# Expert-gate table build: the two weight parts of odd batches summed by the matmul, with the matching vector-engine step changed

A Trainium2 kernel in raw Bass, reviewed for correctness before it was run.

## The reference

~~~python
import jax
import jax.numpy as jnp
from jax import lax
import numpy as np
D_MODEL = 1024
BATCH = 1
SEQ = 256
DEPTH = 2
HGRN_HEADS = 4
HGRN_DIM = 128
HGRN_WIDTH = HGRN_HEADS * HGRN_DIM
RET_HEADS = 4
RET_DIM = 128
RET_WIDTH = RET_HEADS * RET_DIM
SWA_Q_HEADS = 8
SWA_KV_HEADS = 2
SWA_DIM = 64
SWA_Q_WIDTH = SWA_Q_HEADS * SWA_DIM
SWA_KV_WIDTH = SWA_KV_HEADS * SWA_DIM
WINDOW = 128
SWA_BLOCK = 128
N_BRANCHES = 3
CHUNK = 64
ROPE_THETA = 10000.0
N_MEM = 256
X_HEADS = 4
X_DIM = D_MODEL // X_HEADS
PEER_HEADS = 8
PEER_N_KEYS = 128
PEER_N_EXPERTS = PEER_N_KEYS * PEER_N_KEYS
PEER_TOPK = 16
PEER_QDIM = 256
PEER_HALF = PEER_QDIM // 2
PEER_TOK_BLOCK = 128
EPS = 1e-6
NEG_BIG = -1e30
TINY = 1e-30
IN_SIZES = (HGRN_WIDTH,) * 4 + (RET_WIDTH,) * 4 + (SWA_Q_WIDTH, SWA_KV_WIDTH, SWA_KV_WIDTH, N_BRANCHES * D_MODEL)
IN_COLS = int(sum(IN_SIZES))
IN_SPLITS = tuple(int(c) for c in np.cumsum(IN_SIZES)[:-1])
kernel_name = 'hybrid_hgrn2_retnet_swa_peer'
def rmsnorm(x, g):
    xf = x.astype(jnp.float32)
    y = xf * lax.rsqrt(jnp.mean(xf * xf, axis=-1, keepdims=True) + EPS)
    if g is not None:
        y = y * g.astype(jnp.float32)
    return y.astype(x.dtype)
def rope(a, pos, inv_freq):
    ang = pos.astype(jnp.float32)[:, :, None, None] * inv_freq
    cos, sin = jnp.cos(ang), jnp.sin(ang)
    a1, a2 = jnp.split(a.astype(jnp.float32), 2, axis=-1)
    return jnp.concatenate([a1 * cos - a2 * sin, a2 * cos + a1 * sin], axis=-1).astype(a.dtype)
def split_heads(a, n):
    return a.reshape(a.shape[0], a.shape[1], n, -1)
def bhtd(a):
    return jnp.swapaxes(a, 1, 2)
def to_chunks(a):
    b, h, t, d = a.shape
    return jnp.moveaxis(a.reshape(b, h, t // CHUNK, CHUNK, d), 2, 0)
def from_chunks(a):
    n, b, h, c, d = a.shape
    return jnp.moveaxis(a, 0, 2).reshape(b, h, n * c, d)
def hgrn2_chunkwise(q, k, v, log_f):
    f32 = jnp.float32
    b, h, t, dk = q.shape
    dv = v.shape[-1]
    causal = jnp.tril(jnp.ones((CHUNK, CHUNK), dtype=bool))[:, :, None]
    def step(state, inp):
        qc, kc, vc, gc = inp
        cum = jnp.cumsum(gc, axis=2)
        o_inter = jnp.einsum('bhtk,bhkv->bhtv', qc * jnp.exp(cum), state)
        rel = jnp.where(causal, cum[:, :, :, None, :] - cum[:, :, None, :, :], NEG_BIG)
        scores = jnp.einsum('bhtk,bhsk,bhtsk->bhts', qc, kc, jnp.exp(rel))
        o = o_inter + jnp.einsum('bhts,bhsv->bhtv', scores, vc)
        last = cum[:, :, -1:, :]
        state = jnp.exp(last[:, :, 0, :, None]) * state + jnp.einsum('bhsk,bhsv->bhkv', kc * jnp.exp(last - cum), vc)
        return state, o
    s0 = jnp.zeros((b, h, dk, dv), f32)
    xs = tuple(to_chunks(a.astype(f32)) for a in (q, k, v, log_f))
    _, o = lax.scan(step, s0, xs)
    return from_chunks(o).astype(q.dtype)
def retention_chunkwise(q, k, v, log_gamma):
    f32 = jnp.float32
    b, h, t, dk = q.shape
    dv = v.shape[-1]
    idx = jnp.arange(CHUNK, dtype=f32)
    rel = idx[:, None] - idx[None, :]
    decay = jnp.exp(jnp.where(rel >= 0, log_gamma[:, None, None] * rel, NEG_BIG))
    q_decay = jnp.exp(log_gamma[:, None] * (idx + 1.0))[:, :, None]
    k_decay = jnp.exp(log_gamma[:, None] * (CHUNK - 1.0 - idx))[:, :, None]
    c_decay = jnp.exp(log_gamma * CHUNK)[:, None, None]
    def step(state, inp):
        qc, kc, vc = inp
        o_inter = jnp.einsum('bhtk,bhkv->bhtv', qc, state) * q_decay
        scores = jnp.einsum('bhtk,bhsk->bhts', qc, kc) * decay
        o = o_inter + jnp.einsum('bhts,bhsv->bhtv', scores, vc)
        state = c_decay * state + jnp.einsum('bhsk,bhsv->bhkv', kc * k_decay, vc)
        return state, o
    s0 = jnp.zeros((b, h, dk, dv), f32)
    xs = tuple(to_chunks(a.astype(f32)) for a in (q, k, v))
    _, o = lax.scan(step, s0, xs)
    return from_chunks(o).astype(q.dtype)
def swa_sink_attention(q, k, v, sinks):
    f32 = jnp.float32
    b, hq, t, dh = q.shape
    hkv = k.shape[1]
    g = hq // hkv
    nb = t // SWA_BLOCK
    qb = q.reshape(b, hkv, g, nb, SWA_BLOCK, dh)
    def band(a):
        ab = a.reshape(b, hkv, nb, SWA_BLOCK, dh)
        prev = jnp.pad(ab, ((0, 0), (0, 0), (1, 0), (0, 0), (0, 0)))[:, :, :-1]
        return jnp.concatenate([prev, ab], axis=3)
    kw, vw = band(k), band(v)
    s = jnp.einsum('bhgnqd,bhnkd->bhgnqk', qb, kw).astype(f32) * (dh ** -0.5)
    qi = jnp.arange(SWA_BLOCK)[:, None] + SWA_BLOCK
    ki = jnp.arange(2 * SWA_BLOCK)[None, :]
    rel = qi - ki
    in_window = (rel >= 0) & (rel < WINDOW)
    has_prev = (jnp.arange(nb) > 0)[:, None, None] | (ki >= SWA_BLOCK)[None]
    s = jnp.where(in_window[None] & has_prev, s, NEG_BIG)
    sink = sinks.astype(f32).reshape(1, hkv, g, 1, 1, 1)
    m = jnp.maximum(jnp.max(s, axis=-1, keepdims=True), sink)
    p = jnp.exp(s - m)
    denom = jnp.sum(p, axis=-1, keepdims=True) + jnp.exp(sink - m)
    o = jnp.einsum('bhgnqk,bhnkd->bhgnqd', p / denom, vw.astype(f32))
    return o.reshape(b, hq, t, dh).astype(q.dtype)
def memory_cross_attention(h, m, wq, wk, wv, wo):
    b, t, d = h.shape
    nm = m.shape[1]
    q = (h @ wq).reshape(b, t, X_HEADS, X_DIM)
    k = (m @ wk).reshape(b, nm, X_HEADS, X_DIM)
    v = (m @ wv).reshape(b, nm, X_HEADS, X_DIM)
    s = jnp.einsum('bthd,bmhd->bhtm', q, k).astype(jnp.float32) * (X_DIM ** -0.5)
    p = jax.nn.softmax(s, axis=-1)
    o = jnp.einsum('bhtm,bmhd->bthd', p, v.astype(jnp.float32)).reshape(b, t, d).astype(h.dtype)
    return o @ wo
def peer_ffn(h, wq, sub_keys, u_tab, v_tab):
    f32 = jnp.float32
    b, t, d = h.shape
    q = (h @ wq).reshape(b, t, PEER_HEADS, 2, PEER_HALF)
    s = jnp.einsum('bthpd,phnd->bthpn', q, sub_keys).astype(f32)
    sv, si = lax.top_k(s, PEER_TOPK)
    cand = (sv[..., 0, :, None] + sv[..., 1, None, :]).reshape(b, t, PEER_HEADS, PEER_TOPK * PEER_TOPK)
    cv, ci = lax.top_k(cand, PEER_TOPK)
    e1 = jnp.take_along_axis(si[..., 0, :], ci // PEER_TOPK, axis=-1)
    e2 = jnp.take_along_axis(si[..., 1, :], ci % PEER_TOPK, axis=-1)
    n_blk = (b * t) // PEER_TOK_BLOCK
    n_sel = PEER_HEADS * PEER_TOPK
    idx = (e1 * PEER_N_KEYS + e2).reshape(n_blk, PEER_TOK_BLOCK, n_sel)
    gate = jax.nn.softmax(cv, axis=-1).reshape(n_blk, PEER_TOK_BLOCK, n_sel)
    hb = h.reshape(n_blk, PEER_TOK_BLOCK, d)
    def block(args):
        hh, ii, gg = args
        act = jax.nn.gelu(jnp.einsum('td,ted->te', hh, u_tab[ii]).astype(f32), approximate=False)
        return jnp.einsum('te,ted->td', gg * act, v_tab[ii].astype(f32)).astype(hh.dtype)
    return lax.map(block, (hb, idx, gate)).reshape(b, t, d)
def setup_inputs(seed: int = 0) -> dict:
    key = jax.random.key(seed)
    ks = jax.random.split(key, 24)
    f32 = jnp.float32
    nrm = lambda k, shape, scale: jax.random.normal(k, shape, f32) * scale
    gain = lambda k, shape: 1.0 + 0.02 * jax.random.normal(k, shape, f32)
    offset = jax.random.randint(ks[2], (BATCH, 1), 0, 4096, dtype=jnp.int32)
    positions = offset + jnp.arange(SEQ, dtype=jnp.int32)[None, :]
    return {
        'x': nrm(ks[0], (BATCH, SEQ, D_MODEL), 1.0),
        'mem': nrm(ks[1], (BATCH, N_MEM, D_MODEL), 1.0),
        'positions': positions,
        'ln_mix': gain(ks[3], (DEPTH, D_MODEL)),
        'w_in': nrm(ks[4], (DEPTH, D_MODEL, IN_COLS), D_MODEL ** -0.5),
        'lb_param': nrm(ks[5], (DEPTH, HGRN_WIDTH), 1.0),
        'hgrn_norm': gain(ks[6], (DEPTH, HGRN_WIDTH)),
        'swa_sinks': nrm(ks[7], (DEPTH, SWA_Q_HEADS), 0.5),
        'w_br_hgrn': nrm(ks[8], (DEPTH, HGRN_WIDTH, D_MODEL), HGRN_WIDTH ** -0.5),
        'w_br_ret': nrm(ks[9], (DEPTH, RET_WIDTH, D_MODEL), RET_WIDTH ** -0.5),
        'w_br_swa': nrm(ks[10], (DEPTH, SWA_Q_WIDTH, D_MODEL), SWA_Q_WIDTH ** -0.5),
        'w_out': nrm(ks[11], (DEPTH, D_MODEL, D_MODEL), D_MODEL ** -0.5),
        'ln_xq': gain(ks[12], (DEPTH, D_MODEL)),
        'ln_xkv': gain(ks[13], (DEPTH, D_MODEL)),
        'w_xq': nrm(ks[14], (DEPTH, D_MODEL, D_MODEL), D_MODEL ** -0.5),
        'w_xk': nrm(ks[15], (DEPTH, D_MODEL, D_MODEL), D_MODEL ** -0.5),
        'w_xv': nrm(ks[16], (DEPTH, D_MODEL, D_MODEL), D_MODEL ** -0.5),
        'w_xo': nrm(ks[17], (DEPTH, D_MODEL, D_MODEL), D_MODEL ** -0.5),
        'ln_ffn': gain(ks[18], (DEPTH, D_MODEL)),
        'peer_wq': nrm(ks[19], (DEPTH, D_MODEL, PEER_HEADS * PEER_QDIM), D_MODEL ** -0.5),
        'peer_keys': nrm(ks[20], (DEPTH, 2, PEER_HEADS, PEER_N_KEYS, PEER_HALF), PEER_HALF ** -0.5),
        'peer_u': nrm(ks[21], (DEPTH, PEER_N_EXPERTS, D_MODEL), D_MODEL ** -0.5),
        'peer_v': nrm(ks[22], (DEPTH, PEER_N_EXPERTS, D_MODEL), PEER_HEADS ** -0.5),
        'ln_final': gain(ks[23], (D_MODEL,)),
    }
def reference(x, mem, positions, ln_mix, w_in, lb_param, hgrn_norm, swa_sinks, w_br_hgrn, w_br_ret, w_br_swa, w_out, ln_xq, ln_xkv, w_xq, w_xk, w_xv, w_xo, ln_ffn, peer_wq, peer_keys, peer_u, peer_v, ln_final):
    f32 = jnp.float32
    b, t, d = x.shape
    swa_inv_freq = ROPE_THETA ** (-jnp.arange(0, SWA_DIM, 2, dtype=f32) / SWA_DIM)
    ret_inv_freq = ROPE_THETA ** (-jnp.linspace(0.0, 1.0, RET_DIM // 2, dtype=f32))
    log_gamma = jnp.log(1.0 - 2.0 ** (-5.0 - jnp.arange(RET_HEADS, dtype=f32)))
    lb_sm = jax.nn.softmax(lb_param.astype(f32), axis=0)
    lower = jnp.cumsum(lb_sm, axis=0) - lb_sm[0]
    for l in range(DEPTH):
        h = rmsnorm(x, ln_mix[l])
        (hq, hf, hi, hg, rq, rk, rv, rg, sq, sk, sv, gate_logits) = jnp.split(h @ w_in[l], IN_SPLITS, axis=-1)
        lb = lower[l]
        z = hf.astype(f32)
        f_gate = lb + (1.0 - lb) * jax.nn.sigmoid(z)
        log_f = jnp.log(jnp.maximum(f_gate, TINY))
        k_in = (1.0 - lb) * jax.nn.sigmoid(-z)
        qa = bhtd(split_heads(jax.nn.silu(hq), HGRN_HEADS)) * (HGRN_DIM ** -0.5)
        oa = hgrn2_chunkwise(qa, bhtd(split_heads(k_in, HGRN_HEADS)), bhtd(split_heads(hi, HGRN_HEADS)), bhtd(split_heads(log_f, HGRN_HEADS)))
        oa = rmsnorm(bhtd(oa).reshape(b, t, HGRN_WIDTH), hgrn_norm[l]) * jax.nn.silu(hg)
        y_a = oa @ w_br_hgrn[l]
        qb = bhtd(rope(split_heads(rq, RET_HEADS), positions, ret_inv_freq))
        kb = bhtd(rope(split_heads(rk, RET_HEADS), positions, ret_inv_freq)) * (RET_DIM ** -0.5)
        ob = retention_chunkwise(qb, kb, bhtd(split_heads(rv, RET_HEADS)), log_gamma)
        ob = rmsnorm(bhtd(ob), None).reshape(b, t, RET_WIDTH) * jax.nn.silu(rg)
        y_b = ob @ w_br_ret[l]
        qc = bhtd(rope(split_heads(sq, SWA_Q_HEADS), positions, swa_inv_freq))
        kc = bhtd(rope(split_heads(sk, SWA_KV_HEADS), positions, swa_inv_freq))
        oc = swa_sink_attention(qc, kc, bhtd(split_heads(sv, SWA_KV_HEADS)), swa_sinks[l])
        y_c = bhtd(oc).reshape(b, t, SWA_Q_WIDTH) @ w_br_swa[l]
        gates = jax.nn.sigmoid(gate_logits.reshape(b, t, N_BRANCHES, d))
        mixed = gates[:, :, 0] * y_a + gates[:, :, 1] * y_b + gates[:, :, 2] * y_c
        x = x + mixed @ w_out[l]
        x = x + memory_cross_attention(rmsnorm(x, ln_xq[l]), rmsnorm(mem, ln_xkv[l]), w_xq[l], w_xk[l], w_xv[l], w_xo[l])
        x = x + peer_ffn(rmsnorm(x, ln_ffn[l]), peer_wq[l], peer_keys[l], peer_u[l], peer_v[l])
    return rmsnorm(x, ln_final)
_drawn_inputs = setup_inputs
def setup_inputs(seed=0):
    import zlib
    import numpy as np
    out = dict(_drawn_inputs(seed))
    spreads = {}
    factors = {'swa_sinks': 4.165, 'ln_xq': 3.651, 'ln_xkv': 3.042, 'ln_final': 2.904}
    for name, (base, spread) in spreads.items():
        noise = np.random.default_rng([zlib.crc32(name.encode()), seed]).standard_normal(out[name].shape)
        drawn = base * np.exp(spread * noise) if base else spread * noise
        out[name] = jnp.asarray(drawn.astype(out[name].dtype))
    for name, factor in factors.items():
        out[name] = (out[name] * factor).astype(out[name].dtype)
    return out
~~~

## The kernel before

This version passed the check below.

Parts that the change does not touch are left out, as marked.

~~~python
from contextlib import ExitStack
import numpy as np
import concourse.bass as bass
from concourse import mybir
ALU = mybir.AluOpType
ACT = mybir.ActivationFunctionType
AX = mybir.AxisListType
F32 = mybir.dt.float32
F32R = mybir.dt.float32r
BF16 = mybir.dt.bfloat16
I32 = mybir.dt.int32
U32 = mybir.dt.uint32
P = 128
D = 1024
KC = D // P
T = 256
NT = T // P
DEPTH = 2
EPS = 1e-6
TINY = 1e-30
NEG_BIG = -1e30
HEADS = 4
SWA_DIM = 64
N_MEM = 256
XH = 4
PH = 8
TOPK = 16
NK = 128
SLOTS = 4
AHEAD = 96
BATCH = 4
CHUNK = 16
CHUNKS = T // CHUNK
BATCHES = T // BATCH
GB = 8
PURE = 9
MIXED = 2
ALONE = PURE * SLOTS + 2
WOVEN = 28
TURN = 2 * AHEAD - NK
G_RQ, G_RK, G_RV, G_RG, G_SQ, G_SKV, G_HF, G_HQ, G_HI, G_HG = range(10)
G_GATE = 10
G_BR0, G_LATE, G_BR1, G_BR2 = 15, 16, 17, 18
G_BR = (G_BR0, G_BR1, G_BR2)
G_OUT, G_XK, G_XQ, G_XV, G_XO = 19, 21, 23, 25, 27
G_WQ = 29
G_AHEAD = 33
G_MAIN = G_AHEAD + AHEAD // SLOTS
N_MAIN = (NK - AHEAD) // 2
G_TAIL = G_MAIN + N_MAIN
N_TAIL = AHEAD // SLOTS
GROUPS = G_TAIL + N_TAIL
T_RQ, T_RV, T_RG, T_SQ, T_SKV, T_HF, T_HQ, T_HI, T_HG, T_GATE = 0, 8, 12, 16, 20, 24, 28, 32, 36, 40
T_LATE = 64
T_BR = (60, 68, 72)
T_OUT, T_XK, T_XQ, T_XV, T_XO, T_WQ, TILES = 76, 84, 92, 100, 108, 116, 132
P_RV, P_SV, P_HI, P_XV, PAIRS = 0, 2, 3, 5, 9
SQUARES = KC + KC + KC // 2
GATES_OF = (0, KC, 2 * KC)
LEVELS = (0, 1, 2, 4, 8, 16, 32, 64, 128)
def lay_constants():
# ... lines 62 to 66 left out
    freq = np.stack([np.tile(ret, 2), np.tile(swa, 4)], 1)
# ... lines 68 to 94 left out
def build(nc, a):
    ctx = ExitStack()
    with ctx:
        def sb(name, shape, dt=F32):
            return ctx.enter_context(nc.sbuf_tensor(name, shape, dt))
        sems = {}
        def sem(name):
            if name not in sems:
                sems[name] = ctx.enter_context(nc.semaphore(name))
# ... lines 104 to 109 left out
        with nc.sbuf_tensor("o_r", [P, 6144], F32R) as o_r:
# ... lines 111 to 135 left out
        with nc.sbuf_tensor("arena_r", [P, 27392], F32R) as arena_r:
# ... lines 137 to 225 left out
        bank = ctx.enter_context(nc.psum_tensor("banks", [P, 8, 512], F32))
# ... lines 227 to 239 left out
        def tile_out(n):
            return bank[:, 4 + n % 2, 0:T]
        def table_out(parity):
            return pview(6 - 4 * parity, 2, "p (t u b) -> p t u b", t=BATCH, u=2)
        def batches_of(q):
# ... lines 245 to 256 left out
        def _(sp):
# ... lines 258 to 274 left out
            for l in range(DEPTH):
                def gate_tile(j, parity):
                    sp.wait_ge(sem("multiplied"), l * NK + j * GB - GB)
                    sp.dma_start(gate_tiles[:, parity], a["gates"][:, :, bass.ds(j * GB, GB), :].rearrange("c p b t -> p c b t")
                                 ).then_inc(sem(f"gate{parity}_loaded"), 16)
                def refills(g, slots=range(SLOTS)):
                    for s in slots:
                        refill(l * GROUPS + g, s)
                with sp.Fori(1, G_MAIN + 1) as g:
                    refills(g)
                for parity in range(2):
                    sp.wait_ge(sem(f"gates_kept{parity}"), l * 128 + 144)
                sp.dma_start(gate_tiles[:, 0], a["gates"][:, :, 0:GB, :].rearrange("c p b t -> p c b t")
                             ).then_inc(sem("gate0_loaded"), 16)
# ... lines 289 to 318 left out
        N_CONST = 4 * 16
# ... lines 320 to 330 left out
        def _(pe):
            pe.wait_ge(sem("setup_dve"), 1)
            for n in range(24):
                pe.matmul(bank[:, 1, :], zeros[:, :], bc(zeros[:, :], 1, 4), start=True, stop=True)
            pe.sem_inc(sem("spread"), 2)
            for s in range(SLOTS):
                pe.sem_inc(sem(f"slot{s}_used"), 1)
            def rms_sums(src, chunks, ready, at, out):
                pe.wait_ge(ready, at)
                for k in range(chunks):
                    m = pe.matmul(out, ones[:, :], src[:, k, :], start=(k == 0), stop=(k == chunks - 1))
                return m
            def rms_pairs(at, b=6):
                for k in range(KC):
# ... lines 345 to 354 left out
            def folded_sum(n):
                pe.wait_ge(sem("tiles_folded"), n + 1)
                pe.matmul(bank[:, 6, 0:T], ones[:, :], square[:, 0, :], start=True, stop=True).then_inc(sem("summed"), 1)
            for l in range(DEPTH):
                def ev(name, n=1, per=1):
# ... lines 360 to 368 left out
                def product3(out, lhs, rhs, first, last):
                    pe.matmul(out, lhs[0], rhs[0], start=first, stop=False)
                    pe.matmul(out, lhs[0], rhs[1], start=False, stop=False)
                    return pe.matmul(out, lhs[1], rhs[0], start=False, stop=last)
                def weights(s, k):
                    return [w[:, s, k * P:(k + 1) * P] for w in (w_hi, w_lo)]
                def feature_tile(g, s, n, src, norm=None, pairs=None, parts=None):
                    wait_tile(g, s)
# ... lines 377 to 386 left out
                def token_pair(g, s, n, src):
                    wait_tile(g, s)
                    wait_tile(g, s + 1)
                    for t in range(NT):
                        bank_free(n + t)
                        for k in range(KC):
                            m = product3(tile_out(t).rearrange("p (a n) -> p a n", a=2),
                                         [v[:, k, t * P:(t + 1) * P] for v in src],
                                         [w[:, s:s + 2, k * P:(k + 1) * P] for w in (w_hi, w_lo)], k == 0, k == KC - 1)
                        m.then_inc(sem("token_half") if t == 0 else sem(f"slot{s}_used"), 1)
                def token_group(g, n, src):
                    for s in (0, 2):
# ... lines 399 to 407 left out
                for t in range(2 * SLOTS):
                    feature_tile(G_RQ + t // SLOTS, t % SLOTS, T_RQ + t, u_r, parts=None if t else "u_ready")
                    if t == 0:
                        folded_pairs(l)
# ... lines 412 to 415 left out
                for n, src in enumerate((rq, rk)):
                    for j in range(2):
                        m = pe.matmul(bank[:, 2 * n + j, :], rot[:, 0, :], src[:, 2 * j:2 * j + 2, :],
                                      start=True, stop=True)
                    m.then_inc(sem("ret_rotated"), 1)
                token_group(G_RV, T_RV, hr)
                group(G_RG, T_RG, feature_tile, hr)
                ev("ret_roped")
                for hd in range(HEADS):
                    pe.matmul(bank[:, hd, 0:2 * P], rk[:, hd, 0:P], rq[:, hd, :], start=True, stop=True)
                    m = pe.matmul(bank[:, hd, 2 * P:3 * P], rk[:, hd, P:T], rq[:, hd, P:T], start=True, stop=True)
                m.then_inc(sem("ret_scored"), 1)
                group(G_SQ, T_SQ, feature_tile, hr)
# ... lines 429 to 432 left out
                def weighted(values, out0):
                    for hd in range(HEADS):
                        o = pview(out0, 2, "p (h t) -> p h t", h=HEADS)[:, hd, :]
                        v = values[:, :, hd * P:(hd + 1) * P]
                        pe.matmul(o[:, 0:P], v[:, 0, :], st[:, hd, 0:P], start=True, stop=True)
                        pe.matmul(o[:, P:T], v[:, 0, :], st[:, hd, P:2 * P], start=True, stop=False)
                        m = pe.matmul(o[:, P:T], v[:, 1, :], st[:, hd, 2 * P:3 * P], start=False, stop=True)
                    return m
                ev("ret_decayed")
                weighted(rv, 6).then_inc(sem("ret_summed"), 1)
                all_free(T_HF)
                for j in range(2):
                    pe.matmul(bank[:, j, :], rot[:, 1, :], wqk[:, 2 * j:2 * j + 2, :], start=True, stop=True)
                pe.matmul(bank[:, 2, 0:T], rot[:, 1, :], wqk[:, 4, :], start=True, stop=True
                          ).then_inc(sem("win_rotated"), 1)
                group(G_HF, T_HF, feature_tile, hr)
                ev("win_roped")
                ev("ret_squared")
                for j in range(2):
                    m = pe.matmul(bank[:, j, :], ones[:, :], rtmp[:, 2 * j:2 * j + 2, :], start=True, stop=True)
                m.then_inc(sem("ret_normsum"), 1)
                group(G_HQ, T_HQ, feature_tile, hr)
                def window_scores(half):
                    p0 = half * SWA_DIM
                    for j in range(4):
                        q = wqk[p0:p0 + SWA_DIM, j, :]
                        k = wqk[p0:p0 + SWA_DIM, 4, :]
                        pe.matmul(bank[:, j, 0:P], q[:, 0:P], k[:, 0:P], start=True, stop=True)
                        m = pe.matmul(bank[:, j, P:3 * P], q[:, P:T], k, start=True, stop=True)
                    m.then_inc(sem("win_scored"), 1)
                def window_turn(half):
# ... lines 464 to 468 left out
                def window_values(half):
# ... lines 470 to 472 left out
                    for j in range(4):
                        v = wv[:, :, p0:p0 + SWA_DIM]
                        pe.matmul(o[p0:p0 + SWA_DIM, j, 0:P], v[:, 0, :], wpt[:, j, 0:P], start=True, stop=True)
                        pe.matmul(o[p0:p0 + SWA_DIM, j, P:T], v[:, 0, :], wpt[:, j, P:2 * P], start=True, stop=False)
                        m = pe.matmul(o[p0:p0 + SWA_DIM, j, P:T], v[:, 1, :], wpt[:, j, 2 * P:3 * P],
                                      start=False, stop=True)
                    m.then_inc(sem("win_summed"), 1)
                ev("ret_rooted")
# ... lines 481 to 498 left out
                def level(i, left=left, right=right):
                    ev("level_ready", i + 1, 9)
                    for j in range(HEADS * NT):
                        m = pe.matmul(pview(0, 2, "p (j t) -> p j t", j=8)[:, j, :], left[:, j * P:(j + 1) * P],
                                      right[:, j * P:(j + 1) * P], start=True, stop=True)
                    m.then_inc(sem("level_scored"), 1)
                def level_across():
                    ev("level_ready", 9, 9)
                    for hd in range(HEADS):
                        m = pe.matmul(bank[:, 2, hd * P:(hd + 1) * P], left[:, hd * T:hd * T + P],
                                      right[:, hd * T + P:(hd + 1) * T], start=True, stop=True)
                    m.then_inc(sem("level_scored"), 1)
                level(0, kin, qin)
                for q in range(12):
                    feature_tile(G_GATE + 2 + q // SLOTS, q % SLOTS, T_GATE + 8 + q, hr)
                    if q % 3:
                        i = q // 3 * 2 + q % 3
                        if i < 8:
                            level(i)
                        else:
                            level_across()
                def branch_group(b):
# ... lines 521 to 541 left out
                with pe.Fori(0, 2) as i:
                    for s in range(SLOTS):
                        feature_tile(G_OUT + i, s, T_OUT + i * SLOTS + s, hr, pairs=None if s else "mixed_low")
                all_free(T_XK)
                ev("mn_low", KC, KC)
# ... lines 547 to 581 left out
                with pe.Fori(0, 2) as i:
                    for s in range(SLOTS):
                        feature_tile(G_XO + i, s, T_XO + i * SLOTS + s, xo_r, pairs=None if s else "xo_low")
                def key_scores(i, r):
                    pe.wait_ge(sem("bank_free"), l * TILES + T_WQ + (i * 2 + r + 1) * SLOTS + 2)
                    pe.wait_ge(sem("keys_out"), l * 4 + i * 2 + r + 1)
                    for t in range(NT):
                        for k in range(SLOTS):
                            m = pe.matmul(bank[:, 2 * r + t, k * P:(k + 1) * P],
                                          pq[:, r * SLOTS + k, t * P:(t + 1) * P],
                                          keys[:, bass.ds((i * 2 + r) * SLOTS + k, 1), :].rearrange("p a n -> p (a n)"),
                                          start=True, stop=True)
                    m.then_inc(sem("keys_scored"), 1)
                ev("keys_loaded", 16, 16)
                settle()
                for i in range(2):
                    for r in range(2):
                        for k in range(SLOTS):
                            first = (i, r) == (0, 0)
                            feature_tile(G_WQ + i * 2 + r, k, T_WQ + (i * 2 + r) * SLOTS + k, v_r if first else hr,
                                         norm=2 if (i, r, k) == (0, 1, 0) else None, parts="v_ready" if first and k == 0 else None)
                            if first and k == 0:
                                folded_sum(l * 2 + 1)
                            if (r, k) == (1, 1):
                                key_scores(i, 0)
                    key_scores(i, 1)
                def up(g, s, b, parity):
                    wait_tile(g, s)
                    pe.wait_ge(sem("up_free"), l * NK + b + 1)
                    for k in range(KC):
                        m = product3(tile_out(parity), weights(s, k), [v[:, k, :] for v in hr], k == 0, k == KC - 1)
                    m.then_inc(sem(f"slot{s}_used"), 1)
                def up_group(i):
                    for s in range(SLOTS):
                        up(G_AHEAD + i, s, i * SLOTS + s, s)
                settle()
                with pe.Fori(0, PURE) as i:
                    up_group(i)
                def selection_turn(t):
                    ev("selected", t + 1, NT)
                    for n in range(3):
                        m = pe.transpose(bank[:, t, n * P:(n + 1) * P], sel[:, t, n, :], ident[:, :])
                    m.then_inc(sem("sel_turned"), 1)
                ev("keys_out", 6, 4)
                for t in range(NT):
                    up(G_AHEAD + PURE, t, PURE * SLOTS + t, t)
                for t in range(NT):
                    selection_turn(t)
                def spread(j, parity):
                    pe.wait_ge(sem("hot_ready"), l * BATCHES + j + 1)
                    pe.wait_ge(sem("spread_free"), l * BATCHES + j + 1)
                    for t in range(BATCH):
                        m = pe.matmul(table_out(parity)[:, t, :, :], one1[:, parity, t, :], one2[:, parity, t, :, :],
                                      start=True, stop=True)
                    m.then_inc(sem("spread"), 1)
                settle()
                for i in range(MIXED):
                    for q in range(WOVEN):
                        for j in batches_of(q):
                            spread(i * (BATCHES // MIXED) + j, j % 2)
                        up(G_AHEAD + PURE + (q + 2) // SLOTS + i * (WOVEN // SLOTS), (q + 2) % SLOTS,
                           ALONE + q + i * WOVEN, q)
                for q in range(ALONE + MIXED * WOVEN, AHEAD):
                    up(G_AHEAD + q // SLOTS, q % SLOTS, q, q)
                ev("sel_turned_out", 2, 2)
                ev("spread_free", BATCHES + 2, BATCHES)
                for b in range(4):
                    pe.matmul(bank[:, b, :], zeros[:, :], bc(zeros[:, :], 1, 4), start=True, stop=True)
                def down(g, s, n, parity):
                    wait_tile(g, s)
                    pe.wait_ge(sem("gated"), l * NK + n + 1)
                    for t in range(NT):
                        for u, v in ((0, 0), (1, 0), (0, 1)):
                            for half in range(2):
                                m = pe.matmul(bank[:, 2 * t + half, :], gated_r[v][:, parity, t * P:(t + 1) * P],
                                              (w_hi, w_lo)[u][:, s, half * 512:(half + 1) * 512],
                                              start=False, stop=True, skip_group_check=True)
                        m.then_inc(sem(f"slot{s}_used") if t else sem("down_half"), 1)
                settle()
                with pe.Fori(0, N_MAIN) as i:
                    for r in range(2):
                        up(G_MAIN + i, 2 * r, AHEAD + i * 2 + r, r)
                        down(G_MAIN + i, 2 * r + 1, i * 2 + r, r)
                settle()
                with pe.Fori(0, N_TAIL) as i:
                    for s in range(SLOTS):
                        down(G_TAIL + i, s, NK - AHEAD + i * SLOTS + s, s % 2)
                pe.wait_ge(sem("up_free"), l * NK + NK + 2)
                for t in range(NT):
                    for k in range(KC):
                        if k % 4 == 0:
                            ev(f"y_out{t}{k // 4}")
                        m = pe.transpose(bank[:, 4 + k // 2, (k % 2) * T + t * P:(k % 2) * T + (t + 1) * P],
                                         y_rows[:, t, k * P:(k + 1) * P], ident[:, :])
                        if t and k % 2:
                            m.then_inc(sem("y_turned"), 1)
            rms_pairs(DEPTH * SQUARES, 0)
        @block.scalar
        def _(act):
# ... lines 681 to 686 left out
            act.sem_inc(sem("keys_read"), 2)
            act.sem_inc(sem("spread_free"), 2)
            for parity in range(2):
                act.sem_inc(sem(f"gates_kept{parity}"), 16)
            act.wait_ge(sem("lb_shifted"), 1)
            act.activation(lbp, lower_all[:, :, :], ACT.Exp).then_inc(sem("lb_exp"), 1)
# ... lines 693 to 713 left out
            for l in range(DEPTH):
# ... lines 715 to 752 left out
                def by_feature(dst):
                    return lambda n: dst[:, bass.ds(n, 1), :]
                def evac_pair(g, s, pair, dst, cols=2 * P):
                    ev("token_half", pair + 1, PAIRS)
# ... lines 757 to 849 left out
                for q in range(12):
                    if q % 3 != 1:
                        level_exp(q // 3 * 2 + (2 if q % 3 else 1))
                    gate_out(8 + q)
                copied(T_BR[0])
# ... lines 855 to 858 left out
                def gates_on(g0, n):
                    return act.activation(gates[:, g0:g0 + n, :], gates[:, g0:g0 + n, :], ACT.Sigmoid)
                gates_on(GATES_OF[0], KC).then_inc(sem("gates_ready"), 1)
                scores_across()
# ... lines 863 to 887 left out
                def square_of(k, n):
                    act.wait_ge(sem("bank_free"), l * TILES + n + k + 3)
                    act.activation(square[:, k, :] if k else fold, x[:, k, :], ACT.Square).then_inc(sem("squared"), 1)
                for k in range(KC):
                    if k < SLOTS:
# ... lines 893 to 936 left out
                for i in range(2):
# ... lines 938 to 948 left out
                    scores_out(1)
                def gelu(g, s, parity, slot):
                    used(act, l * GROUPS + g, s)
                    act.activation(actv[:, slot, :] if isinstance(slot, int) else
                                   actv[:, bass.ds(slot, 1), :].rearrange("p a t -> p (a t)"),
                                   tile_out(parity), ACT.Gelu).then_inc(sem("up_free"), 1)
                    high_part(l * GROUPS + g + 1, s)
                def gelu_group(i):
# ... lines 957 to 970 left out
                ev("keys_read", 6, 4)
                def spread_out(j, parity, chunk, at):
                    act.wait_ge(sem("spread"), l * BATCHES + j + 3)
                    act.activation(chunk[:, :, at:at + BATCH], table_out(parity).rearrange("p t u b -> p u b t")[:, 0], ACT.Copy
                                   ).then_inc(sem("table_high"), 1)
                per_chunk = CHUNK // BATCH
                def keep_chunk(i, c):
                    act.wait_ge(sem("spread_free"), l * BATCHES + i * (BATCHES // MIXED) + (c + 1) * per_chunk + 2)
                    act.dma_start(a["gates"][bass.ds(i * (CHUNKS // MIXED) + c, 1)].rearrange("c p b t -> (c p) b t"),
                                  stage[:, c % 2]).then_inc(sem(f"gates_kept{c % 2}"), 16)
# ... lines 981 to 994 left out
                for q in range(ALONE + MIXED * WOVEN, AHEAD):
                    gelu(G_AHEAD + q // SLOTS, q % SLOTS, q, q)
                def gated_high(m, parity):
                    act.wait_ge(sem("multiplied"), l * NK + m + 1)
                    act.activation(gated_r[0][:, parity, :], product, ACT.Copy
# ... lines 1000 to 1039 left out
        def _(dve):
# ... lines 1041 to 1106 left out
            for l in range(DEPTH):
# ... lines 1108 to 1129 left out
                def angle(n, dst, quarter):
# ... lines 1131 to 1137 left out
                    dve.tensor_scalar(dst[:, n, :], red_p, -pi, None, ALU.max).then_inc(sem("angles"), 1)
                    ev("angles", 2 * n + (1 if quarter == 0 else 2), 4)
                def scaled_evac(g, s, dst):
                    used(dve, l * GROUPS + g, s)
# ... lines 1142 to 1180 left out
                def rope(dst, rotated, tmp, n, tiles):
                    link(dve.tensor_tensor(tmp, rotated, bc(sinb[:, n, :], 1, tiles), ALU.mult))
                    link(dve.tensor_tensor(dst, dst, bc(cosb[:, n, :], 1, tiles), ALU.mult))
                    return dve.tensor_tensor(dst, dst, tmp, ALU.add)
                out_of_banks(T_RV)
                ev("trig", 2, 2)
# ... lines 1187 to 1203 left out
                low_of(branch_r[1][:, 0, :, :], rrms, branch_r[0][:, 0, :, :], "branch_high", 1, 4, "branch_low")
                mx2 = mx[:, :].rearrange("p (j t) -> p j t", t=2)
                def window_low(half):
                    p0 = half * SWA_DIM
# ... lines 1208 to 1210 left out
                def window_softmax(half, between=None):
# ... lines 1212 to 1218 left out
                    link(dve.tensor_tensor(esink[:, :].rearrange("p (j t) -> p j t", t=2), sk, mx2, ALU.subtract))
                    dve.tensor_scalar(negm[:, :], mx[:, :], -1.0, None, ALU.mult).then_inc(sem("win_max"), 1)
                    if between:
                        between()
# ... lines 1223 to 1248 left out
                def halves(v, m):
                    return v.rearrange("p (b s m) -> p b s m", s=2, m=m)
                def span_of(m):
                    c = halves(cum, m)
                    dve.tensor_tensor(halves(span, m)[:, :, 0, :], bc(c[:, :, 0, m - 1], 2, m), c[:, :, 0, :],
                                      ALU.subtract).then_inc(sem("span_ready"), 1)
                def take_level(i):
                    ev("level_scored", i + 1, 9)
                    if i == 0:
                        return dve.tensor_tensor(st2, scored, bc(bc(ident[:, :], 1, 2), 1, HEADS), ALU.mult)
                    settle()
                    return dve.copy_predicated(st2, bc(bc(level_mask[:, i - 1, :], 1, 2), 1, HEADS), scored)
                def first_span():
                    window_low(0)
# ... lines 1263 to 1289 left out
                def gate_branch(b, tiles=range(SLOTS)):
                    g0 = GATES_OF[b]
                    ev("gates_ready", b + 1, 3)
                    for s in tiles:
# ... lines 1294 to 1297 left out
                        if b == 0:
                            dve.tensor_tensor(o, y, g, ALU.mult).then_inc(sem("bank_free"), 1)
                        else:
                            dve.tensor_tensor(g, y, g, ALU.mult).then_inc(sem("bank_free"), 1)
                            out_of_banks(T_BR[b] + s + 1)
                            if b == 2:
                                dve.wait_ge(sem("mixed_ready"), l * 2 * SLOTS + s + 1)
                            dve.tensor_tensor(mixed_end[s], mixed_end[s] if b == 2 else o, g, ALU.add).then_inc(sem("mixed_ready"), 1)
                            if b == 2 and s:
                                low_mixed(s - 1)
# ... lines 1308 to 1329 left out
                def fold_tile(n, k):
                    dve.wait_ge(sem("squared"), l * SQUARES + KC // 2 + n * KC + k + 1)
                    if k > 1:
                        dve.wait_ge(sem("tile_added"), (l * 2 + n) * (KC - 2) + k - 1)
                    dve.tensor_tensor(fold if k < KC - 1 else square[:, 0, :], fold, square[:, k, :], ALU.add
                                      ).then_inc(sem("tile_added" if k < KC - 1 else "tiles_folded"), 1)
                for k in range(KC):
                    if k < SLOTS:
# ... lines 1338 to 1351 left out
                ev("x_scored")
                link(dve.tensor_reduce(mx[:, :], four.rearrange("p b (c m) -> p (b c) m", c=2), AX.X, ALU.max))
                dve.tensor_scalar(negm[:, :], mx[:, :], -(2 * P) ** -0.5, None, ALU.mult).then_inc(sem("x_max"), 1)
                ev("x_exp", 8, 8)
                link(dve.reciprocal(rsum[:, :], rsum[:, :]))
# ... lines 1357 to 1406 left out
                    every(lambda vals, ids, data, work: dve.max_index(ids[:, 8:16], vals[:, 8:16], work))
                for q in range(4):
                    ev("keys_out", q + 3, 4)
                    top16([(best[:, t, 2 * q + k // 2, k % 2, :], idx[:, t, 2 * q + k // 2, k % 2, :],
                            kscore[:, q % 2, t, k, :], work[:, t, k, :]) for t in range(NT) for k in range(SLOTS)],
                          "keys_read")
                for t in range(NT):
                    link(dve.tensor_copy(idxb[:, t], idx[:, t]))
                    link(dve.tensor_tensor(cand.rearrange("p h (i j) -> p h i j", i=TOPK),
                                           bc(best[:, t, :, 0, :], 3, TOPK), bc(best[:, t, :, 1, :], 2, TOPK), ALU.add))
                    top16([(cbest[:, t, hd], cidx[:, hd], cand[:, hd], candw[:, hd]) for hd in range(PH)])
                    link(dve.tensor_copy(gsum[:, t], cbest[:, t, :, 0]))
                    dve.tensor_tensor(cbest[:, t], cbest[:, t], bc(gsum[:, t], 2, TOPK), ALU.subtract
                                      ).then_inc(sem("cand_max"), 1)
                    cflat = cidx.rearrange("p h k -> p (h k)")
                    dve.tensor_single_scalar(cij[:, 0, :], cflat, 4, ALU.logical_shift_right)
                    link(dve.tensor_single_scalar(cij[:, 1, :], cflat, 15, ALU.bitwise_and))
                    link(dve.tensor_copy(cijb, cij))
                    for side in range(2):
                        link(dve.tensor_tensor(hot, bc(cijb[:, side, :], 2, TOPK), bc(iota[:, 0:TOPK], 1, P), ALU.is_equal))
                        hot4 = hot.rearrange("p (h k) i -> p h k i", h=PH)
                        link(dve.tensor_tensor(hot4, hot4, bc(idxb[:, t, :, side, :], 2, TOPK), ALU.mult))
                        link(dve.tensor_reduce(sel[:, t, side, :], hot, AX.X, ALU.add))
                        if t == NT - 1:
                            if side == 0:
                                ev("cand_exp")
                                link(dve.tensor_reduce(gsum, cbest, AX.X, ALU.add))
                                link(dve.reciprocal(gsum, gsum))
                            dve.tensor_tensor(sel[:, side, 2, :].rearrange("p (h k) -> p h k", h=PH), cbest[:, side],
                                              bc(gsum[:, side], 2, TOPK), ALU.mult).then_inc(sem("selected"), 1)
                def one_hots(i, j, parity):
                    dve.wait_ge(sem("spread"), l * BATCHES + i * (BATCHES // MIXED) + j + 1)
                    dve.tensor_tensor(one1[:, parity], bc(iota_f[:, :], 1, BATCH),
                                      bc(bank[:, bass.ds(i, 1), j * BATCH:(j + 1) * BATCH].rearrange("p a t -> p (a t)"), 2, P),
                                      ALU.is_equal)
                    for t in range(BATCH):
                        at = bass.ds(i * P + j * BATCH + t, 1)
                        ins = dve.scalar_tensor_tensor(one2[:, parity, t], bc(iota_f[:, :], 1, 2), col2[:, at],
                                                       bank[:, bass.ds(i, 1), :].rearrange(
                                                           "p a (u v t) -> p (a u) v t", u=2, v=2)[
                                                           :, :, 1, j * BATCH + t:j * BATCH + t + 1].to_broadcast([P, 2, P]), ALU.is_equal, ALU.mult)
                    ins.then_inc(sem("hot_ready"), 1)
                per_chunk = CHUNK // BATCH
                def spread_out(i, j, parity):
                    dve.wait_ge(sem("table_high"), l * BATCHES + i * (BATCHES // MIXED) + j + 1)
                    table = table_out(parity).rearrange("p t u b -> p u b t")
                    at = j % per_chunk * BATCH
                    chunk = stage[:, j // per_chunk % 2, :, at:at + BATCH]
                    dve.tensor_tensor(chunk, chunk, table[:, 1], ALU.add).then_inc(sem("spread_free"), 1)
                def low_part(g, s):
                    dve.wait_ge(sem(f"high{s}"), l * GROUPS + g + 1)
                    dve.tensor_tensor(w_lo[:, s, :], ring[:, s, :], w_hi[:, s, :], ALU.subtract
                                      ).then_inc(sem(f"low{s}"), 1)
                settle()
                for i in range(MIXED):
                    dve.wait_ge(sem("sel_turned_out"), l * NT + i + 1)
                    at = bass.ds(i * P, P)
                    w_first, w_whole, w_rest = [bank[:, bass.ds(i, 1), n * P:(n + 1) * P].rearrange("p a t -> p (a t)")
                                                for n in (1, 2, 3)]
                    dve.tensor_tensor(w_rest, w_whole, w_head_r[:, at], ALU.subtract)
                    dve.tensor_copy(w_first, w_head_r[:, at]).then_inc(sem("weights_split"), 1)
                    dve.wait_ge(sem("weights_split"), l * MIXED + i + 1)
                    for q in range(WOVEN):
                        for j in batches_of(q):
                            one_hots(i, j, j % 2)
                            if j > 1:
                                spread_out(i, j - 2, j % 2)
                    for j in range(BATCHES // MIXED - 2, BATCHES // MIXED):
                        spread_out(i, j, j % 2)
                def multiply(m, slot, parity, b):
                    a3 = actv[:, slot, :] if isinstance(slot, int) else \
                        actv[:, bass.ds(slot, 1), :].rearrange("p a t -> p (a t)")
                    if not (isinstance(m, int) and m == 0):
                        dve.wait_ge(sem("gated"), l * NK + m)
                    dve.tensor_tensor(product.rearrange("p (c t) -> p c t", c=CHUNKS),
                                      a3.rearrange("p (c t) -> p c t", c=CHUNKS), gate_tiles[:, parity, :, b, :], ALU.mult
                                      ).then_inc(sem("multiplied"), 1)
                def gated_low(m, parity):
                    dve.wait_ge(sem("gated_high"), l * NK + m + 1)
                    dve.tensor_tensor(gated_r[1][:, parity, :], product, gated_r[0][:, parity, :],
                                      ALU.subtract).then_inc(sem("gated"), 1)
                settle()
                low_part(G_MAIN, 0)
                low_part(G_MAIN, 1)
                dve.wait_ge(sem("up_free"), l * NK + AHEAD + 2)
                ev("gate0_loaded", 16, 128)
                multiply(0, TURN, 0, 0)
                gated_low(0, 0)
                def main(i, last):
                    for r in range(16):
                        n, g = i * 16 + r, G_MAIN + i * 8 + r // 2
                        used(dve, l * GROUPS + g - 1 + r % 2, 3 - 2 * (r % 2))
                        if r % 8 == 7:
                            dve.wait_ge(sem(f"gate{1 - r // 8}_loaded"), l * 128 + i * 16 + 16 * (1 + r // 8))
                        multiply(n + 1, 0 if last and r == 15 else TURN + n + 1, (r + 1) // 8 % 2, (r + 1) % 8)
                        low_part(g + r % 2, 2 - 2 * (r % 2))
                        gated_low(n + 1, (r + 1) % 2)
                        low_part(g + r % 2, 3 - 2 * (r % 2))
                with dve.Fori(0, N_MAIN // 8 - 1) as i:
                    main(i, False)
                main(N_MAIN // 8 - 1, True)
                settle()
                low_part(G_TAIL, 2)
# ... lines 1510 to 1524 left out
                with dve.Fori(0, N_TAIL // 4 - 1) as i:
                    tail(i, False)
                tail(N_TAIL // 4 - 1, True)
                if l + 1 < DEPTH:
                    link(dve.tensor_copy(small[:, :], smalls[:, l + 1, :]))
# ... lines 1530 to 1549 left out
def kernel(x, mem, positions, ln_mix, w_in, lb_param, hgrn_norm, swa_sinks, w_br_hgrn, w_br_ret, w_br_swa, w_out,
# ... lines 1551 to 1554 left out
    def by_chunk(v):
        v = np.asarray(v)
        return np.ascontiguousarray(v.reshape(v.shape[:-1] + (-1, P)).swapaxes(-1, -2))
    def tiles(w):
        rows, cols = w.shape
        return w.reshape(rows // P, P, cols // P, P).transpose(2, 1, 0, 3).reshape(cols // P, P, -1)
    stream = np.empty((DEPTH * GROUPS * SLOTS, P, D), f)
    keys = np.empty((DEPTH, P, 2 * PH, NK), f)
# ... lines 1563 to 1603 left out
    aps = {n: nc.dram_tensor(f"in_{n}", v.shape, mybir.dt.from_np(v.dtype), kind="ExternalInput").ap()
           for n, v in arrays.items()}
    aps["gates"] = nc.dram_tensor("gates_dram", (CHUNKS, P, NK, CHUNK), F32, kind="Internal").ap()
    aps["out"] = nc.dram_tensor("out_dram", (P, KC, T), F32, kind="ExternalOutput").ap()
    build(nc, aps)
    r = run_bass_kernel_spmd(nc, [{f"in_{n}": v for n, v in arrays.items()}], core_ids=[0])
    y = r.results[0]["out_dram"]
    return np.ascontiguousarray(y.transpose(2, 1, 0)).reshape(1, T, D)
~~~

## The change

The gate table of each token is a one-hot matmul whose weights come as a head and a remainder. Both products used to land side by side in PSUM, where ScalarE copied the first into `stage` and VectorE added the second. For odd batches, TensorE now accumulates both products into one PSUM region, so ScalarE's copy already carries the full sum. VectorE drops its 512-element add on those batches and keeps only a one-column copy that releases the banks through `spread_free`, which balances the load between the engines.

~~~diff
--- before.py
+++ after.py
@@ -630,10 +630,15 @@
                 def spread(j, parity):
                     pe.wait_ge(sem("hot_ready"), l * BATCHES + j + 1)
                     pe.wait_ge(sem("spread_free"), l * BATCHES + j + 1)
                     for t in range(BATCH):
-                        m = pe.matmul(table_out(parity)[:, t, :, :], one1[:, parity, t, :], one2[:, parity, t, :, :],
-                                      start=True, stop=True)
+                        if parity:
+                            for u in range(2):
+                                m = pe.matmul(table_out(parity)[:, t, 0, :], one1[:, parity, t, :], one2[:, parity, t, u, :],
+                                              start=(u == 0), stop=(u == 1))
+                        else:
+                            m = pe.matmul(table_out(parity)[:, t, :, :], one1[:, parity, t, :], one2[:, parity, t, :, :],
+                                          start=True, stop=True)
                     m.then_inc(sem("spread"), 1)
                 settle()
                 for i in range(MIXED):
                     for q in range(WOVEN):
@@ -1448,8 +1453,11 @@
                     ins.then_inc(sem("hot_ready"), 1)
                 per_chunk = CHUNK // BATCH
                 def spread_out(i, j, parity):
                     dve.wait_ge(sem("table_high"), l * BATCHES + i * (BATCHES // MIXED) + j + 1)
+                    if parity:
+                        dve.tensor_copy(mx[:, 0:1], bank[:, 0, 0:1]).then_inc(sem("spread_free"), 1)
+                        return
                     table = table_out(parity).rearrange("p t u b -> p u b t")
                     at = j % per_chunk * BATCH
                     chunk = stage[:, j // per_chunk % 2, :, at:at + BATCH]
                     dve.tensor_tensor(chunk, chunk, table[:, 1], ALU.add).then_inc(sem("spread_free"), 1)
~~~

## The check

The check is the build for the chip, then a run in the instruction-level simulator with its race detector on. The run must end, and the outputs must be finite and agree with the reference within bounds. The ways it can end:

A. it passes
B. a data race: two accesses to the same memory (SBUF, PSUM or DRAM) that nothing orders, a PSUM bank conflict among them
C. a semaphore race: a wait that different increments can meet, or an increment or clear that is not ordered with a wait and can change what the wait sees
D. deadlock or hang: instructions wait on each other for ever, whether the build finds the cycle, the simulator stops, or the run times out
E. NaN or inf turns up in an output or on the way
F. wrong values: finite, but they differ from the reference by more than the check allows
G. a read of memory that was never written or still holds another tile's data, or an access out of bounds
H. the build refuses the kernel: no space, an operand or instruction that the hardware rules do not allow, or a check of the builder such as low-precision accumulation
I. the chip stops the program with an error

## The review, before the run

**Accumulation in PSUM (odd batches).** `table_out(1)` is `pview(2, 2, ...)`, banks 2 and 3. Each bank holds two tokens at 2 × 128 columns.
- For each `t`, `u=0` runs with start and `u=1` with stop, back to back, into `table_out(parity)[:, t, 0, :]`.
- The Trainium skill's PSUM page says a starting matmul clears the written-bits of the whole bank on the quadrants it writes. The start of `t=1` therefore clears the bits of `t=0`, but that group is already closed and its data stays.
- No two groups are open at once in a bank. `weighted` already uses the same pattern, with a closed group and then a two-step group in the same bank.
- Output, `one1[:, parity, t, :]` and `one2[:, parity, t, u, :]` are all 128 wide.

**Unwritten columns.** The `u=1` columns of banks 2 and 3 are no longer written by `spread`. ScalarE reads only `rearrange("p t u b -> p u b t")[:, 0]`, and VectorE returns before its `table[:, 1]` read when parity is odd. Afterwards the `zeros` matmuls rewrite banks 0 to 3 in full with start set, so `down` still finds every bit set.

**Parity agreement.** PE calls `spread(i * 32 + j, j % 2)`. VectorE calls `spread_out(i, j - 2, j % 2)`, then batches 30 and 31 with `j % 2`. 32 is even, so local and global parity agree. All of these are Python integers, so the branches are resolved at build time.

**`spread_free` counts.** ScalarE starts it at 2 and VectorE adds one per batch on either branch. That gives 66 after layer 0, which is `BATCHES + 2`.
- `spread(j)` waits for `j + 1`, so batches 0 to j-2 have been released.
- `keep_chunk` waits for `(c + 1) * 4 + 2` plus its base, which is exactly the end of its chunk.
- Neither number changes, and the increments still come in VectorE program order.

**Release of banks 2 and 3.** The copy that increments `spread_free` follows `dve.wait_ge(sem("table_high"), ... + j + 1)`. `table_high` fires when ScalarE's copy out of the banks completes. PE can overwrite only after ScalarE has read.

**`stage` into the DMA.** Odd columns are now final after ScalarE's write. The chain is ScalarE write, `table_high`, VectorE wait, small copy, `spread_free`, ScalarE wait, `dma_start`. It is fully ordered, and reuse of `stage` is unchanged.

**Read of `bank[:, 0, 0:1]`.** This is the new access that most needs checking.
- Column 0 of bank 0 was written on all 128 partitions by `selection_turn(0)`, and VectorE has waited for `sel_turned_out`, so it is not an uninitialised read.
- While batches run, PE writes banks 2, 3, 6, 7 and, in `up`, 4 and 5. ScalarE should have finished with bank 0 once the first `sel_turned_out` fires.
- In the second half `i=1`, VectorE's own selection data is in bank 1 and nobody else touches bank 0.
- The `zeros` matmul into bank 0 waits for `ev("spread_free", BATCHES + 2, BATCHES)`, which includes the last small copy. No bank conflict follows.

**Write of `mx[:, 0:1]`.** `mx` is softmax scratch, eight columns wide and filled again by its maximum reduction before use. Consecutive writes are ordered without a direct link. The copy for batch j waits on `table_high(j)`, which follows `spread(j)`, which waited for release j-2, the previous write of the same column. For j=33 the release needed is batch 31, so the chain also holds across the halves. The remaining doubt is the allocation of `mx`, which is not shown. It is indexed as a tensor of its own (`mx[:, :]`), like `negm` and `rsum`, so aliasing with live gate data is unlikely. This line deserves the least trust.

**One-hot reuse.** `one_hots` still waits on `spread`, which is incremented by the last matmul of the batch, now `t=3, u=1`. Matmuls complete in order, so all reads of `one1` and `one2` precede it.

**Numerics.** Head plus remainder is summed in fp32 PSUM instead of in a separate fp32 add. The difference is rounding only.

**Build rules.** A one-column fp32 PSUM-to-SBUF copy on VectorE is legal. N=128 matmuls are already used in this kernel.

A 93%, B 3%, C 1%, D 0.5%, E 0.5%, F 1%, G 0.5%, H 0.4%, I 0.1%

Forecast: A

## The result

The version passed the check. It also gave the right result on a Trainium2 chip.

## An earlier try

An earlier version of this change failed with a semaphore race:

~~~text
SemaphoreRace: DVE (I-16512) increments semaphore 185:spread_free from 3 to 4 and is not ordered after PE (I-4609)'s wait for it >= 3, which can be met by DVE (I-16504) (incremented it to 3) and also by this update: on hardware the wait may pass after either.
~~~

From that version to this one:

~~~diff
--- before.py
+++ after.py
@@ -1449,19 +1449,19 @@
                         ins = dve.scalar_tensor_tensor(one2[:, parity, t], bc(iota_f[:, :], 1, 2), col2[:, at],
                                                        bank[:, bass.ds(i, 1), :].rearrange(
                                                            "p a (u v t) -> p (a u) v t", u=2, v=2)[
                                                            :, :, 1, j * BATCH + t:j * BATCH + t + 1].to_broadcast([P, 2, P]), ALU.is_equal, ALU.mult)
                     ins.then_inc(sem("hot_ready"), 1)
                 per_chunk = CHUNK // BATCH
                 def spread_out(i, j, parity):
                     dve.wait_ge(sem("table_high"), l * BATCHES + i * (BATCHES // MIXED) + j + 1)
                     if parity:
-                        dve.sem_inc(sem("spread_free"), 1)
+                        dve.tensor_copy(mx[:, 0:1], bank[:, 0, 0:1]).then_inc(sem("spread_free"), 1)
                         return
                     table = table_out(parity).rearrange("p t u b -> p u b t")
                     at = j % per_chunk * BATCH
                     chunk = stage[:, j // per_chunk % 2, :, at:at + BATCH]
                     dve.tensor_tensor(chunk, chunk, table[:, 1], ALU.add).then_inc(sem("spread_free"), 1)
                 def low_part(g, s):
                     dve.wait_ge(sem(f"high{s}"), l * GROUPS + g + 1)
                     dve.tensor_tensor(w_lo[:, s, :], ring[:, s, :], w_hi[:, s, :], ALU.subtract
                                       ).then_inc(sem(f"low{s}"), 1)
~~~

## Which parts matter

Each of these was run through the same check:

- the change without its part at lines 634 to 635 (from `m = pe.matmul(table_out(parity)[:, t, :, :], one1[:, parity, t, :], on`) of the kernel before: passed the check
- the change without its part at lines 1452 to 1452 (from `table = table_out(parity).rearrange("p t u b -> p u b t")`) of the kernel before: gave wrong values ("output 0 (1, 256, 1024): relative error 9.973e-01 (under 2e-2 is asked for); farthest at (0, 15, 149): 5.188454627990723 for -11.601564407348633")

## Why

**The release of the banks decides whether this holds.** `spread_free` starts at 2. Batch 0 raises it to 3 through its `dve.tensor_tensor(chunk, chunk, table[:, 1], ALU.add).then_inc(...)`, and batch 1 raises it to 4. `spread(2)` waits for `j + 1` = 3, which must mean that batch 0's add has finished reading `table[:, 1]` in banks 6 and 7.

The earlier try released odd batches with `dve.sem_inc(sem("spread_free"), 1)` and failed. The tool named the update "from 3 to 4" as one that could also meet PE's wait for 3.

Between the two releases VectorE runs `one_hots` for batch 3. Its wait on `spread`, and batch 1's wait on `table_high`, depend on PE and ScalarE for batch 1. Neither depends on batch 0's add having finished. The Trainium skill's PSUM page says an increment on a sequencer-only instruction is no completion signal, and that one attached to an engine instruction fires at its completion.

The passing version hangs the increment on `dve.tensor_copy(mx[:, 0:1], bank[:, 0, 0:1])`. This copy goes through VectorE's strict in-order queue behind the add. Its value is never needed; its place in the queue is. It was the only difference between the failing and the passing version.

**The two halves of the change belong together, in one direction.** Odd batches now leave the `u=1` columns of banks 2 and 3 unwritten. If VectorE still added `table[:, 1]`, it would add what lay there. In the shown code the last writer of those columns before a layer's batches is `key_scores(i, 1)`, which fills `bank[:, 2 * r + t, ...]` for `r = 1`. The run without the VectorE part gave wrong values, relative error 9.973e-01. The stale data was finite, so no NaN appeared.

**The accumulation.** `start=(u == 0), stop=(u == 1)` opens and closes one group per token before the next begins. The start of the next token in the bank clears written-bits only of a finished group, and its data stays. With start on both matmuls, the second would overwrite the head with the remainder (not run).

**What the check does not settle about it.** With the TensorE part left out, odd batches get only the head, because VectorE no longer adds the remainder. That run also passed. The remainder is therefore too small to matter under the 2e-2 bound, and the pass does not show that it is added. That rests on the start and stop flags.

**Other accesses.** ScalarE alone reads banks 2 and 3 during the batches, and PE's next write there waits for the copy, which waits for `table_high`. Bank 0 column 0 was written by `selection_turn(0)`. Its next PE write, the `zeros` matmul, waits for `spread_free` at 66 in layer 0, which includes the last batch's copy. `mx` is softmax scratch: the cross-attention softmax is shown filling it again before use, while the fill of the window softmax, which comes first in the next layer, is in omitted lines.

The allocation of `mx` and the producer of `sel_turned_out` are in omitted lines. The passed check, with its clean race detector run and its right values, is the evidence for them.

## On a chip

The version gave the right result on a Trainium2 chip. Nothing shown says that this run settles whether the remainder is added. One good run does not rule out a timing-dependent PSUM collision; the Trainium skill's PSUM page says the hardware does not arbitrate these, so freedom from them rests on the semaphore chain in the code. Nothing shown measures whether the change is faster.

## The review in hindsight

The forecast was right. The count of `spread_free` and the chain from ScalarE's copy over `table_high` to the release, which the review traced, are sound, but the earlier try had both as well and failed.

There is a real gap in the reason given. The review closes the semaphore with "the increments still come in VectorE program order". The `dve.sem_inc` of the earlier try also stood in program order, and it raced. What matters is that the increment rides on an engine instruction, which goes through VectorE's in-order queue behind the add; the race detector raised no complaint about it. The review never asks why an otherwise useless copy is there, although its result is never needed. That question leads straight to the point.

It named `mx` as the place of least trust. The fragile place was the kind of instruction that carries the increment, on the same line.

"The difference is rounding only" agrees with the code. The run without the TensorE part shows that the check would not have noticed a remainder missing from the odd batches.

## What to carry to other kernels

When a release loses the work it was attached to, look at what carries the increment now. A bare semaphore increment in the same instruction stream does not wait for the engine's earlier instructions to complete, so it can meet a wait meant for one of them; in this kernel a one-column copy in VectorE's in-order queue carries it. When a producer stops writing part of a PSUM region, find every reader of that part, since old finite data gives wrong values and no NaN. Where a correction term is small against the tolerance, a pass does not show that it is applied.
